# A change to a kernel

A Trainium2 kernel in Tile for eight cores. Each change is traced through the code before it is run; then its result is given, and at the end why.

## The inputs

From the reference program:

~~~python
D_MODEL = 2048
BATCH = 1
SEQ = 256
DEPTH = 1
PLE_DIM = 256
D_CONV = D_MODEL // 2
CONV_K = 3
D_REC = D_MODEL // 2
HG_HEAD_DIM = 128
HG_HEADS = D_REC // HG_HEAD_DIM
HG_VDIM = D_REC // HG_HEADS
CHUNK = 64
EPS = 1e-6
LB_FLOOR = 1e-30
IN_SPLITS = [D_CONV, D_CONV, D_CONV, D_CONV,
             D_REC, D_REC, D_REC, D_REC,
             D_MODEL, D_MODEL]
IN_COLS = sum(IN_SPLITS)
kernel_name = "hybrid_shortconv_hgrn2_gated_merge"
_drawn_inputs = setup_float32
def setup_float32(seed: int = 0) -> dict:
    key = jax.random.key(0)
    ks = jax.random.split(key, 16)
    f32 = jnp.float32
    nrm = lambda k, shp: jax.random.normal(k, shp, f32)
    return {
        "x": nrm(ks[0], (BATCH, SEQ, D_MODEL)),
        "p": nrm(ks[1], (DEPTH, BATCH, SEQ, PLE_DIM)),
        "norm_mix_g": 1.0 + 0.02 * nrm(ks[2], (DEPTH, D_MODEL)),
        "w_in": nrm(ks[3], (DEPTH, D_MODEL, IN_COLS)) * D_MODEL ** -0.5,
        "conv_w": nrm(ks[4], (DEPTH, CONV_K, D_CONV)) * CONV_K ** -0.5,
        "lb_param": 0.1 * nrm(ks[5], (DEPTH, D_REC)),
        "hg_norm_g": 1.0 + 0.02 * nrm(ks[6], (DEPTH, D_REC)),
        "w_a_out": nrm(ks[7], (DEPTH, D_CONV, D_MODEL)) * D_CONV ** -0.5,
        "w_b_out": nrm(ks[8], (DEPTH, D_REC, D_MODEL)) * D_REC ** -0.5,
        "w_o": nrm(ks[9], (DEPTH, D_MODEL, D_MODEL)) * D_MODEL ** -0.5,
        "ple_norm_g": 1.0 + 0.02 * nrm(ks[10], (DEPTH, D_MODEL)),
        "w_ple_gate": nrm(ks[11], (DEPTH, D_MODEL, D_MODEL)) * D_MODEL ** -0.5,
        "w_ple_proj": nrm(ks[12], (DEPTH, PLE_DIM, D_MODEL)) * PLE_DIM ** -0.5,
        "final_norm_g": 1.0 + 0.02 * nrm(ks[13], (D_MODEL,)),
    }
def setup_float32(seed=0):
    import zlib
    import numpy as np
    out = dict(_drawn_inputs(seed))
    spreads = {}
    factors = {'norm_mix_g': 4.066,
     'hg_norm_g': 64.0,
     'ple_norm_g': 64.0,
     'final_norm_g': 7.689,
     'p': 8.0,
     'w_ple_gate': 8.0,
     'w_ple_proj': 8.0}
    for name, (base, spread) in spreads.items():
        noise = np.random.default_rng([zlib.crc32(name.encode()), seed]).standard_normal(out[name].shape)
        drawn = base * np.exp(spread * noise) if base else spread * noise
        out[name] = __import__('jax').numpy.asarray(drawn.astype(out[name].dtype))
    for name, factor in factors.items():
        out[name] = (out[name] * factor).astype(out[name].dtype)
    return out
def setup_inputs():
    return {k: jnp.asarray(v).astype(jnp.bfloat16) for k, v in setup_float32(0).items()}
~~~

## The kernel

This version passes the check below.

~~~python
import ml_dtypes
import numpy as np
import concourse.bass as bass
from concourse import mybir
from concourse.kernels.custom_comms.operand import DstId, remote_transfer
from concourse.libnrt import PhysicalAddress, get_dma_mask_from_physical, logical_to_physical_core_id
FULL = ("core_a", "core_b", "hbm")
BF = mybir.dt.bfloat16
F32 = mybir.dt.float32
U8 = mybir.dt.uint8
ACTF = mybir.ActivationFunctionType
ALU = mybir.AluOpType
EPS = 1e-6
LEVELS = (0, 1, 2, 4, 8, 16, 32, 64)
def input_shard_spec():
    cols = (None, None, FULL)
    return {
        "w_a_out": cols,
        "w_b_out": cols,
        "w_o": cols,
        "w_ple_gate": cols,
        "w_ple_proj": cols,
        "conv_w": cols,
        "hg_norm_g": (None, FULL),
        "ple_norm_g": (None, FULL),
        "final_norm_g": (FULL,),
    }
def _constants():
    s = np.arange(128)[:, None]
    t = np.arange(128)[None, :]
    masks = []
    for b in LEVELS:
        if b == 0:
            mk = s == t
        else:
            mk = (s // (2 * b) == t // (2 * b)) & ((s // b) % 2 == 0) & ((t // b) % 2 == 1)
        masks.append(mk)
    return np.stack(masks, axis=1).astype(np.uint8)
def _engines(src, dst, taken, n):
    free = get_dma_mask_from_physical(src, dst) & ~taken
    mine = [e for e in range(16) if free >> e & 1][:n]
    assert len(mine) == n
    return sum(1 << e for e in mine)
def kernel(tc, ins, outs):
    nc = tc.nc
    out = outs[0]
    V, S, G, T, SP = nc.vector, nc.scalar, nc.gpsimd, nc.tensor, nc.sync
    masks_d = nc.inline_tensor(_constants().reshape(128, -1), name="hg_masks")
    ident_d = nc.inline_tensor(np.eye(128).astype(ml_dtypes.bfloat16), name="ident_bf")
    identf_d = nc.inline_tensor(np.eye(128).astype(np.float32), name="ident_f32")
    pid = SP.partition_id()
    with (
        tc.sbuf_pool(name="w", bufs=1) as wp,
        tc.sbuf_pool(name="act", bufs=1) as ap,
        tc.sbuf_pool(name="tmp", bufs=2) as tp,
        tc.psum_pool(name="ps", bufs=4) as pp,
    ):
        ya_all = ap.tile([128, 8, 256], BF, name="ya_all")
        yb_all = ap.tile([128, 8, 256], BF, name="yb_all")
        m_all = [ap.tile([128, 8, 2, 128], BF, name=f"m_all{h}") for h in range(2)]
        z_all = [ap.tile([128, 8, 2, 128], BF, name=f"z_all{h}") for h in range(2)]
        s_all = [ap.tile([128, 8, 1], F32, name=f"s_all{h}") for h in range(2)]
        o_all = [ap.tile([128, 8, 258], BF, name=f"o_all{h}") for h in range(2)]
        L = [ap.tile([128, 2, 256], F32, name=f"L{i}") for i in range(4)]
        shared = [*L, ya_all, yb_all, *m_all, *z_all, *s_all, *o_all]
        x0 = ins["x"][0]
        xtm = ap.tile([128, 2, 2048], BF, name="xtm")
        xv = x0.rearrange("(h p) d -> p h d", p=128)
        ident = wp.tile([128, 128], BF, name="ident")
        identf = wp.tile([128, 128], F32, name="identf")
        masks = wp.tile([128, len(LEVELS), 128], U8, name="masks")
        rows = ap.tile([32, 128], BF, name="rows")
        V.memset(rows[:], 0.0)
        S.dma_start(out=ident[:], in_=ident_d[:, :])
        S.dma_start(out=rows[0:16, :], in_=ins["norm_mix_g"][0].rearrange("(a p) -> a p", p=128))
        S.dma_start(out=rows[16:19, :], in_=ins["conv_w"][0])
        S.dma_start(out=rows[19:20, :], in_=ins["hg_norm_g"][:, :])
        S.dma_start(out=rows[20:22, :], in_=ins["ple_norm_g"][0].rearrange("(a p) -> a p", p=128))
        wiv = ins["w_in"][0].rearrange("(a p) n -> p a n", p=128)
        def wtile():
            return wp.tile([128, 8, 256], BF, name="wt", tag="wt", bufs=4)
        def pair_cols(s0, s1):
            return pid * 128 + (pid % 2) * ((s1 - s0) * 1024 - 128) + s0 * 1024
        phases = [pair_cols(4, 5), pair_cols(6, 7), pair_cols(0, 2), pair_cols(1, 3), pid * 256 + 8192, pid * 256 + 10240]
        wt = []
        def load_phase(ph, parts=1):
            for a in range(2):
                t = wtile()
                n = 8 // parts
                for j in range(parts):
                    SP.dma_start(out=t[:, j * n:(j + 1) * n, :],
                                 in_=wiv[:, 8 * a + j * n:8 * a + (j + 1) * n, bass.ds(phases[ph], 256)])
                wt.append(t)
        t0, t1 = wtile(), wtile()
        wt += [t0, t1]
        for c in range(4):
            SP.dma_start(out=xtm[:, :, c * 512:(c + 1) * 512], in_=xv[:, :, c * 512:(c + 1) * 512])
            t = wt[c // 2]
            SP.dma_start(out=t[:, (c % 2) * 4:(c % 2) * 4 + 4, :],
                         in_=wiv[:, 4 * c:4 * c + 4, bass.ds(phases[0], 256)])
        S.dma_start(out=identf[:], in_=identf_d[:, :])
        load_phase(1)
        S.dma_start(out=masks[:].rearrange("p l t -> p (l t)"), in_=masks_d[:, :])
        for ph in range(2, 6):
            load_phase(ph)
        xown = ap.tile([128, 2, 256], BF, name="xown")
        SP.dma_start(out=xown[:], in_=xv[:, :, bass.ds(pid * 256, 256)])
        w_a, w_b = wtile(), wtile()
        SP.dma_start(out=w_a[:], in_=ins["w_a_out"][0].rearrange("(a p) n -> p a n", p=128))
        SP.dma_start(out=w_b[:], in_=ins["w_b_out"][0].rearrange("(a p) n -> p a n", p=128))
        pt = ap.tile([128, 2, 256], BF, name="pt")
        SP.dma_start(out=pt[:], in_=ins["p"][0, 0].rearrange("(h p) d -> p h d", p=128))
        w_pr = wp.tile([128, 2, 256], BF, name="w_pr")
        SP.dma_start(out=w_pr[:], in_=ins["w_ple_proj"][0].rearrange("(a p) n -> p a n", p=128))
        g3 = wp.tile([128, 256], BF, name="g3")
        SP.dma_start(out=g3[:], in_=ins["final_norm_g"][:].partition_broadcast(128))
        w_o = wp.tile([128, 16, 256], BF, name="w_o")
        w_g = wp.tile([128, 16, 256], BF, name="w_g")
        def load_late(dst, src):
            v = ins[src][0].rearrange("(a p) n -> p a n", p=128)
            G.memset(dst[0:1, 0:16:8, 0:1], 0.0)
            for a in range(2):
                SP.dma_start(out=dst[:, a * 8:a * 8 + 8, :], in_=v[:, a * 8:a * 8 + 8, :])
        mhalf = wp.tile([128, 2], F32, name="mhalf")
        V.memset(mhalf[:], -0.5)
        ones_b = wp.tile([128, 128], BF, name="ones_b")
        V.memset(ones_b[:], 1.0)
        AT = ap.tile([128, 3, 128], BF, name="AT")
        V.memset(AT[:], 0.0)
        cu = ap.tile([128, 258], F32, name="cu")
        V.memset(cu[:, 0:2], 0.0)
        qbs = [ap.tile([128, 256], BF, name=f"qb{i}") for i in range(2)]
        kbs = [ap.tile([128, 256], BF, name=f"kb{i}") for i in range(2)]
        for t in (*qbs, *kbs):
            V.memset(t[:], 0.0)
        def psum(shape, dt=F32, tag="ps", bufs=4):
            return pp.tile(shape, dt, name=tag, tag=tag, bufs=bufs)
        with tc.collective(
            replica_groups=[list(range(8))], shared_outs=[t[:] for t in shared], sems=14
        ) as cc:
            sems = list(cc.sems)
            def gather(dst, src, pattern):
                sem = sems.pop(0)
                inc = cc.remote_dma_broadcast_einops(dst, src, remote_sem=sem, repeat=pattern)
                cc.wait_inc(sem, inc, acquire=[dst])
            def swap(dst, src):
                sem = sems.pop(0)
                for arm in tc.SwitchCoreId([mybir.EngineType.Pool], n=128):
                    r = arm.logical % 8
                    taken, ts = 0, []
                    for d in range(2):
                        ph = logical_to_physical_core_id(arm.logical - r % 2 + d, 0, trn_type="TRN2")
                        pa = PhysicalAddress.from_phys(ph)
                        mask = _engines(arm.pa.phys, ph, taken, 8)
                        taken |= mask
                        ts.append(remote_transfer(dst_ids=[DstId(rid=pa.rid, pnc=pa.pnc)], dma_engine_mask=mask,
                                                  remote_sem=sem.sem, src=src[:, d, :], dst=dst[:, r % 2, :]))
                    cc.remote_dma_fused(ts)
                cc.wait_inc(sem, 16, acquire=[dst])
            def rsqrt_mean(r, total, n):
                w = r.shape[1]
                V.tensor_scalar(r[:], total, 1.0 / n, EPS, ALU.mult, ALU.add)
                G.tensor_tensor(r[:], r[:], mhalf[:, 0:w], ALU.pow)
            def token_bcast(r, dst):
                for h in range(2):
                    T.matmul(dst[:, h * 128:(h + 1) * 128], r[:, h:h + 1].to_broadcast([128, 128]), identf[:],
                             start=True, stop=True)
            gp = psum([128, 32], BF, tag="tr", bufs=2)
            T.transpose(gp[:, 0:32], rows[:], ident[0:32, 0:32])
            gcol = wp.tile([128, 22], F32, name="gcol")
            V.tensor_copy(gcol[:], gp[:, 0:22])
            gbf = wp.tile([128, 16], BF, name="gbf")
            V.tensor_copy(gbf[:], gp[:, 0:16])
            xT = ap.tile([128, 16, 256], BF, name="xT")
            sqp = ap.tile([128, 2, 4], F32, name="sqp")
            def proj_part(ps, w, k0, k1, off):
                for k in range(k0, k1):
                    for d in range(2):
                        T.matmul(ps[d][:], w[:, k - off, d * 128:(d + 1) * 128], xT[:, k, :],
                                 start=(k == 0), stop=(k == 15))
            def x_chunk(c):
                for h in range(2):
                    junk = tp.tile([128, 512], BF, name="junk")
                    S.activation(junk[:], xtm[:, h, c * 512:(c + 1) * 512], ACTF.Square,
                                 accum_out=sqp[:, h, c:c + 1])
                tps = psum([128, 4, 256], BF, tag="tr", bufs=2)
                for kk in range(4):
                    for h in range(2):
                        T.transpose(tps[:, kk, h * 128:(h + 1) * 128],
                                    xtm[:, h, (4 * c + kk) * 128:(4 * c + kk + 1) * 128], ident[:])
                V.tensor_tensor(xT[:, 4 * c:4 * c + 4, :], tps[:],
                                gbf[:, 4 * c:4 * c + 4].unsqueeze(2).to_broadcast([128, 4, 256]), ALU.mult)
            ps = [psum([128, 256]) for _ in range(2)]
            x_chunk(0)
            for c in range(4):
                if c < 3:
                    x_chunk(c + 1)
                proj_part(ps, wt[c // 2], 4 * c, 4 * c + 4, (c // 2) * 8)
            r1 = ap.tile([128, 2], F32, name="r1")
            V.tensor_reduce(r1[:], sqp[:], mybir.AxisListType.X, ALU.add)
            rsqrt_mean(r1, r1[:], 2048)
            rps = psum([128, 256], F32, tag="tr", bufs=2)
            token_bcast(r1, rps)
            rbc = ap.tile([128, 256], F32, name="rbc")
            V.tensor_copy(rbc[:], rps[:])
            def f32t(name):
                return ap.tile([128, 256], F32, name=name)
            def scaled(ps, dst):
                V.tensor_tensor(dst, ps[:], rbc[:], ALU.mult)
            def pair_out(ps, i):
                u = tp.tile([128, 2, 256], F32, name="u")
                for d in range(2):
                    scaled(ps[d], u[:, d, :])
                swap(L[i][:], u)
            pair_out(ps, 0)
            Q, K, f, sq = f32t("Q"), f32t("K"), f32t("f"), f32t("sq")
            def level_mm(b):
                i = LEVELS.index(b) if b < 128 else len(LEVELS)
                qb, kb = qbs[i % 2], kbs[i % 2]
                if b == 0:
                    S.copy(qb[:], Q[:])
                    S.copy(kb[:], K[:])
                else:
                    def half(t, w):
                        return t[:].rearrange("p (n two b) -> p n two b", two=2, b=b)[:, :, w, :]
                    S.copy(half(qb, 1), half(Q, 1))
                    S.copy(half(kb, 0), half(K, 0))
                lp = psum([128, 2, 128], F32, tag="lv", bufs=2)
                yield
                if b < 128:
                    for tl in range(2):
                        sl = slice(tl * 128, tl * 128 + 128)
                        T.matmul(lp[:, tl, :], kb[:, sl], qb[:, sl], start=True, stop=True)
                    mk = masks[:, i, :].unsqueeze(1).to_broadcast([128, 2, 128])
                    V.copy_predicated(AT[:, 0:3:2, :], mk, lp[:])
                else:
                    T.matmul(lp[:, 0, :], kb[:, 0:128], qb[:, 128:256], start=True, stop=True)
                    V.tensor_copy(AT[:, 1, :], lp[:, 0, :])
            def hgrn():
                S.activation(f[:], L[0][:, 1, :], ACTF.Sigmoid)
                S.activation(sq[:], L[0][:, 0, :], ACTF.Sigmoid)
                S.activation(K[:], L[0][:, 1, :], ACTF.Sigmoid, scale=-1.0)
                V.tensor_tensor(Q[:], L[0][:, 0, :], sq[:], ALU.mult)
                V.tensor_scalar(f[:], f[:], 1e-30, None, ALU.add)
                pend = level_mm(0)
                next(pend)
                V.tensor_tensor(Q[:], Q[:], f[:], ALU.mult)
                Tb = f
                b = 1
                while True:
                    nxt = level_mm(b)
                    next(nxt)
                    if b < 128:
                        n = 128 // b
                        q4 = Q[:].rearrange("p (n two b) -> p n two b", two=2, b=b)
                        k4 = K[:].rearrange("p (n two b) -> p n two b", two=2, b=b)
                        tv = Tb[:].rearrange("p (n two) -> p n two", two=2)
                        V.tensor_tensor(q4[:, :, 1, :], q4[:, :, 1, :],
                                        tv[:, :, 0].unsqueeze(2).to_broadcast([128, n, b]), ALU.mult)
                        V.tensor_tensor(k4[:, :, 0, :], k4[:, :, 0, :],
                                        tv[:, :, 1].unsqueeze(2).to_broadcast([128, n, b]), ALU.mult)
                        if b < 64:
                            T2 = ap.tile([128, n], F32, name=f"T{2 * b}")
                            V.tensor_tensor(T2[:], tv[:, :, 0], tv[:, :, 1], ALU.mult)
                            Tb = T2
                    yield
                    for _ in pend:
                        pass
                    pend = nxt
                    if b == 128:
                        break
                    b *= 2
                yield
                for _ in pend:
                    pass
            hg = hgrn()
            def step(n=1):
                for _ in range(n):
                    next(hg, None)
            def phase(ph, steps):
                ps = [psum([128, 256]) for _ in range(2)]
                for c in range(4):
                    proj_part(ps, wt[2 * ph + c // 2], 4 * c, 4 * c + 4, (c // 2) * 8)
                    step(steps[c])
                return ps
            pair_out(phase(1, (0, 0, 0, 1)), 1)
            ps = phase(2, (1, 1, 1, 1))
            og = L[1][:, 1, :]
            vT = ap.tile([128, 256], BF, name="vT")
            S.copy(vT[:], L[1][:, 0, :])
            sog = f32t("sog")
            S.activation(sog[:], og, ACTF.Sigmoid)
            pair_out(ps, 2)
            vps = psum([128, 2, 128], BF, tag="tr", bufs=2)
            for h in range(2):
                T.transpose(vps[:, h, :], vT[:, h * 128:(h + 1) * 128], ident[:])
            vv = ap.tile([128, 2, 128], BF, name="vv")
            V.tensor_copy(vv[:], vps[:])
            V.scalar_tensor_tensor(sog[:], sog[:], gcol[:, 19:20], og, ALU.mult, ALU.mult)
            pair_out(phase(3, (1, 1, 1, 1)), 3)
            V.tensor_tensor(cu[:, 2:258], L[2][:, 0, :], L[2][:, 1, :], ALU.mult)
            cv = f32t("cv")
            V.tensor_scalar(cv[:], cu[:, 2:258], gcol[:, 18:19], None, ALU.mult)
            V.scalar_tensor_tensor(cv[:], cu[:, 1:257], gcol[:, 17:18], cv[:], ALU.mult, ALU.add)
            V.scalar_tensor_tensor(cv[:], cu[:, 0:256], gcol[:, 16:17], cv[:], ALU.mult, ALU.add)
            sg = ap.tile([128, 2, 2, 256], F32, name="sg")
            sza = f32t("sza")
            ya = ap.tile([128, 256], BF, name="ya")
            ps = phase(4, (1, 1, 1, 1))
            V.tensor_tensor(cv[:], cv[:], L[3][:, 0, :], ALU.mult)
            S.activation(sza[:], L[3][:, 1, :], ACTF.Sigmoid)
            V.tensor_tensor(sza[:], sza[:], L[3][:, 1, :], ALU.mult)
            V.tensor_tensor(ya[:], cv[:], sza[:], ALU.mult)
            gather(ya_all[:], ya[:], "R p t -> S p R t")
            load_late(w_o, "w_o")
            for c in range(2):
                scaled(ps[c], sg[:, 0, c, :])
            step(20)
            ops = psum([128, 256], F32, tag="lv", bufs=2)
            T.matmul(ops[:], vv[:, 0, :], AT[:, 0:2, :].rearrange("p a t -> p (a t)"), start=True, stop=False)
            T.matmul(ops[:, 128:256], vv[:, 1, :], AT[:, 2, :], start=False, stop=True)
            osq = ap.tile([128, 256], BF, name="osq")
            S.activation(osq[:], ops[:], ACTF.Square)
            ps = [psum([128, 256]) for _ in range(2)]
            proj_part(ps, wt[10], 0, 4, 0)
            sps = psum([128, 2], F32, tag="tr", bufs=2)
            for h in range(2):
                T.matmul(sps[:, h:h + 1], osq[:, h * 128:(h + 1) * 128], ones_b[:, 0:1], start=True, stop=True)
            ro = ap.tile([128, 2], F32, name="ro")
            rsqrt_mean(ro, sps[:], 128)
            proj_part(ps, wt[10], 4, 8, 0)
            proj_part(ps, wt[11], 8, 10, 8)
            bps = psum([128, 256], F32, tag="tr", bufs=2)
            token_bcast(ro, bps)
            rst = f32t("rst")
            V.tensor_tensor(rst[:], bps[:], sog[:], ALU.mult)
            yb = ap.tile([128, 256], BF, name="yb")
            V.tensor_tensor(yb[:], ops[:], rst[:], ALU.mult)
            gather(yb_all[:], yb[:], "R p t -> S p R t")
            load_late(w_g, "w_ple_gate")
            proj_part(ps, wt[11], 10, 16, 8)
            for c in range(2):
                S.activation(sg[:, 0, c, :], sg[:, 0, c, :], ACTF.Sigmoid)
            for c in range(2):
                scaled(ps[c], sg[:, 1, c, :])
                S.activation(sg[:, 1, c, :], sg[:, 1, c, :], ACTF.Sigmoid)
            xTo = ap.tile([128, 2, 256], F32, name="xTo")
            xps = psum([128, 2, 256], BF, tag="tr", bufs=2)
            pps = psum([128, 2, 256], BF, tag="tr", bufs=2)
            for c in range(2):
                for h in range(2):
                    T.transpose(xps[:, c, h * 128:(h + 1) * 128], xown[:, h, c * 128:(c + 1) * 128], ident[:])
                    T.transpose(pps[:, c, h * 128:(h + 1) * 128], pt[:, h, c * 128:(c + 1) * 128], ident[:])
            V.tensor_copy(xTo[:], xps[:])
            xTg = ap.tile([128, 2, 256], F32, name="xTg")
            for c in range(2):
                V.tensor_scalar(xTg[:, c, :], xTo[:, c, :], gcol[:, 20 + c:21 + c], None, ALU.mult)
            pT = ap.tile([128, 2, 256], BF, name="pT")
            V.tensor_copy(pT[:], pps[:])
            pj = ap.tile([128, 2, 256], F32, name="pj")
            for h in range(2):
                ps = psum([128, 256])
                for c in range(2):
                    T.matmul(ps[:], pT[:, c, h * 128:(h + 1) * 128], w_pr[:, c, :], start=(c == 0), stop=(c == 1))
                S.copy(pj[:, h, :], ps[:])
            for h in range(2):
                ts = slice(h * 128, h * 128 + 128)
                pa = psum([128, 2, 128])
                for c in range(2):
                    for k in range(8):
                        T.matmul(pa[:, c, :], w_a[:, k, c * 128:(c + 1) * 128], ya_all[:, k, ts],
                                 start=(k == 0), stop=(k == 7))
                pb = psum([128, 2, 128])
                for c in range(2):
                    for k in range(8):
                        T.matmul(pb[:, c, :], w_b[:, k, c * 128:(c + 1) * 128], yb_all[:, k, ts],
                                 start=(k == 0), stop=(k == 7))
                ma = tp.tile([128, 2, 128], F32, name="ma")
                V.tensor_tensor(ma[:], pa[:], sg[:, 0, :, ts], ALU.mult)
                mb = tp.tile([128, 2, 128], F32, name="mb")
                V.tensor_tensor(mb[:], pb[:], sg[:, 1, :, ts], ALU.mult)
                m = tp.tile([128, 2, 128], BF, name="m")
                V.tensor_tensor(m[:], ma[:], mb[:], ALU.add)
                gather(m_all[h][:], m[:], "R p c t -> S p R c t")
            x2t = ap.tile([128, 2, 256], F32, name="x2t")
            for h in range(2):
                ts = slice(h * 128, h * 128 + 128)
                ps = psum([128, 2, 128])
                for c in range(2):
                    for k in range(16):
                        T.matmul(ps[:, c, :], w_o[:, k, c * 128:(c + 1) * 128], m_all[h][:, k // 2, k % 2, :],
                                 start=(k == 0), stop=(k == 15))
                z = tp.tile([128, 2, 128], BF, name="z")
                for c in range(2):
                    V.scalar_tensor_tensor(z[:, c, :], ps[:, c, :], gcol[:, 20 + c:21 + c], xTg[:, c, ts],
                                           ALU.mult, ALU.add)
                gather(z_all[h][:], z[:], "R p c t -> S p R c t")
                x2 = tp.tile([128, 2, 128], F32, name="x2")
                V.tensor_tensor(x2[:], ps[:], xTo[:, :, ts], ALU.add)
                xt = psum([128, 2, 128], F32, tag="tr", bufs=2)
                for c in range(2):
                    T.transpose(xt[:, c, :], x2[:, c, :], identf[:])
                V.tensor_copy(x2t[:, h, :], xt[:].rearrange("p c t -> p (c t)"))
                s2 = tp.tile([128, 1], F32, name="s2")
                j2 = tp.tile([128, 256], BF, name="j2")
                S.activation(j2[:], xt[:].rearrange("p c t -> p (c t)"), ACTF.Square, accum_out=s2[:])
                gather(s_all[h][:], s2[:], "R p o -> S p R o")
            for h in range(2):
                r2 = tp.tile([128, 1], F32, name="r2")
                V.tensor_reduce(r2[:], s_all[h][:].rearrange("p r o -> p o r"), mybir.AxisListType.X, ALU.add)
                rsqrt_mean(r2, r2[:], 2048)
                ps = psum([128, 256])
                for k in range(16):
                    T.matmul(ps[:], z_all[h][:, k // 2, k % 2, :], w_g[:, k, :], start=(k == 0), stop=(k == 15))
                gt = tp.tile([128, 256], F32, name="gt")
                S.activation(gt[:], ps[:], ACTF.Sigmoid, scale=r2[:])
                V.tensor_tensor(gt[:], gt[:], pj[:, h, :], ALU.mult)
                x3 = tp.tile([128, 256], F32, name="x3")
                V.tensor_tensor(x3[:], gt[:], x2t[:, h, :], ALU.add)
                z3 = tp.tile([128, 258], BF, name="z3")
                V.tensor_tensor(z3[:, 0:256], x3[:], g3[:], ALU.mult)
                j3 = tp.tile([128, 256], BF, name="j2")
                s3 = tp.tile([128, 1], F32, name="s2")
                S.activation(j3[:], x3[:], ACTF.Square, accum_out=s3[:])
                V.tensor_copy(z3[:, 256:257], s3[:])
                V.tensor_tensor(z3[:, 257:258], s3[:], z3[:, 256:257], ALU.subtract)
                gather(o_all[h][:], z3[:], "R p d -> S p R d")
            for h in range(2):
                r3 = tp.tile([128, 1], F32, name="r3")
                V.tensor_reduce(r3[:], o_all[h][:, :, 256:258], mybir.AxisListType.XY, ALU.add)
                rsqrt_mean(r3, r3[:], 2048)
                of = tp.tile([128, 8, 256], BF, name="of")
                V.tensor_scalar(of[:], o_all[h][:, :, 0:256], r3[:], None, ALU.mult)
                SP.dma_start(out=out[0, h * 128:(h + 1) * 128, :], in_=of[:].rearrange("p r d -> p (r d)"))
~~~

## The check

Each version is built for the chip and then run in the instruction-level simulator with its race detector on. The run must end, and the outputs must be finite and agree with the reference within bounds. A version can fail by a data race, a semaphore race, a deadlock, NaN or inf, wrong values, a read of memory that it has not written, or a refusal by the build. The simulator fills memory that was never written with NaN and refuses most reads of bytes that still belong to an earlier tile. Tile gives a tile its slot at its first write; tiles of one tag take their slots in the order in which the code first writes them, while other ready work may be reordered; a deadlock over slots is found when the kernel is built. The race detector takes semaphore waits and drains, with what follows from them, as order. Queue order serves between TensorE's matmuls and transposes, except in the row-tile case below; on another engine it does not order a compute instruction's write after an earlier compute instruction's read, whatever the distance. It also counts as data races, when nothing orders them, two engines on one PSUM bank and 32-partition quadrant, reads included; two matmuls from different row tiles of one tiling mode into one bank and quadrant; and two Pool instructions in which different Q7 cores both read or both write the same 16 partitions, the cores being counted from each operand's start partition. A wait on an engine's compute instruction covers its earlier compute instructions. Most reads of SBUF or PSUM bytes last written under another tensor's name are refused, padding included.

## Change 1, to the kernel above

~~~diff
--- before.py
+++ after.py
@@ -57,25 +57,28 @@
     ):
         ya_all = ap.tile([128, 8, 256], BF, name="ya_all")
         yb_all = ap.tile([128, 8, 256], BF, name="yb_all")
-        m_all = [ap.tile([128, 8, 2, 128], BF, name=f"m_all{h}") for h in range(2)]
+        m_all = [ap.tile([128, 8, 2, 64], BF, name=f"m_all{h}") for h in range(4)]
         z_all = [ap.tile([128, 8, 2, 128], BF, name=f"z_all{h}") for h in range(2)]
         s_all = [ap.tile([128, 8, 1], F32, name=f"s_all{h}") for h in range(2)]
-        o_all = [ap.tile([128, 8, 258], BF, name=f"o_all{h}") for h in range(2)]
+        o_all = [ap.tile([128, 8, 256], BF, name=f"o_all{h}") for h in range(2)]
+        t_all = [ap.tile([128, 8, 1], F32, name=f"t_all{h}") for h in range(2)]
         L = [ap.tile([128, 2, 256], F32, name=f"L{i}") for i in range(4)]
-        shared = [*L, ya_all, yb_all, *m_all, *z_all, *s_all, *o_all]
+        shared = [*L, ya_all, yb_all, *m_all, *z_all, *s_all, *o_all, *t_all]
         x0 = ins["x"][0]
         xtm = ap.tile([128, 2, 2048], BF, name="xtm")
         xv = x0.rearrange("(h p) d -> p h d", p=128)
         ident = wp.tile([128, 128], BF, name="ident")
         identf = wp.tile([128, 128], F32, name="identf")
         masks = wp.tile([128, len(LEVELS), 128], U8, name="masks")
+        grow = ap.tile([16, 128], BF, name="grow")
+        S.dma_start(out=grow[:], in_=ins["norm_mix_g"][0].rearrange("(a p) -> a p", p=128))
+        S.dma_start(out=ident[:], in_=ident_d[:, :])
+        warm = ap.tile([128, 256], BF, name="warm")
+        V.memset(warm[:], 0.0)
+        wact = ap.tile([128, 1], F32, name="wact")
+        S.activation(wact[:], warm[:, 0:1], ACTF.Sigmoid)
         rows = ap.tile([32, 128], BF, name="rows")
         V.memset(rows[:], 0.0)
-        S.dma_start(out=ident[:], in_=ident_d[:, :])
-        S.dma_start(out=rows[0:16, :], in_=ins["norm_mix_g"][0].rearrange("(a p) -> a p", p=128))
-        S.dma_start(out=rows[16:19, :], in_=ins["conv_w"][0])
-        S.dma_start(out=rows[19:20, :], in_=ins["hg_norm_g"][:, :])
-        S.dma_start(out=rows[20:22, :], in_=ins["ple_norm_g"][0].rearrange("(a p) -> a p", p=128))
         wiv = ins["w_in"][0].rearrange("(a p) n -> p a n", p=128)
         def wtile():
             return wp.tile([128, 8, 256], BF, name="wt", tag="wt", bufs=4)
@@ -98,28 +101,26 @@
             t = wt[c // 2]
             SP.dma_start(out=t[:, (c % 2) * 4:(c % 2) * 4 + 4, :],
                          in_=wiv[:, 4 * c:4 * c + 4, bass.ds(phases[0], 256)])
-        S.dma_start(out=identf[:], in_=identf_d[:, :])
+        SP.dma_start(out=identf[:], in_=identf_d[:, :])
         load_phase(1)
-        S.dma_start(out=masks[:].rearrange("p l t -> p (l t)"), in_=masks_d[:, :])
-        for ph in range(2, 6):
-            load_phase(ph)
+        SP.dma_start(out=rows[0:3, :], in_=ins["conv_w"][0])
+        SP.dma_start(out=rows[3:4, :], in_=ins["hg_norm_g"][:, :])
+        SP.dma_start(out=rows[4:6, :], in_=ins["ple_norm_g"][0].rearrange("(a p) -> a p", p=128))
+        SP.dma_start(out=masks[:].rearrange("p l t -> p (l t)"), in_=masks_d[:, :])
+        pt = ap.tile([128, 2, 256], BF, name="pt")
+        w_pr = wp.tile([128, 2, 256], BF, name="w_pr")
+        g3 = wp.tile([128, 256], BF, name="g3")
         xown = ap.tile([128, 2, 256], BF, name="xown")
-        SP.dma_start(out=xown[:], in_=xv[:, :, bass.ds(pid * 256, 256)])
-        w_a, w_b = wtile(), wtile()
-        SP.dma_start(out=w_a[:], in_=ins["w_a_out"][0].rearrange("(a p) n -> p a n", p=128))
-        SP.dma_start(out=w_b[:], in_=ins["w_b_out"][0].rearrange("(a p) n -> p a n", p=128))
-        pt = ap.tile([128, 2, 256], BF, name="pt")
-        SP.dma_start(out=pt[:], in_=ins["p"][0, 0].rearrange("(h p) d -> p h d", p=128))
-        w_pr = wp.tile([128, 2, 256], BF, name="w_pr")
-        SP.dma_start(out=w_pr[:], in_=ins["w_ple_proj"][0].rearrange("(a p) n -> p a n", p=128))
-        g3 = wp.tile([128, 256], BF, name="g3")
-        SP.dma_start(out=g3[:], in_=ins["final_norm_g"][:].partition_broadcast(128))
+        w_a = wp.tile([128, 8, 256], BF, name="w_a")
+        w_b = wp.tile([128, 8, 256], BF, name="w_b")
         w_o = wp.tile([128, 16, 256], BF, name="w_o")
         w_g = wp.tile([128, 16, 256], BF, name="w_g")
-        def load_late(dst, src):
+        def after(dst, src):
+            V.tensor_copy(dst, src)
+        def load_late(dst, src, gate, nk):
             v = ins[src][0].rearrange("(a p) n -> p a n", p=128)
-            G.memset(dst[0:1, 0:16:8, 0:1], 0.0)
-            for a in range(2):
+            for a in range(nk):
+                after(dst[0:1, a * 8, 0:1], gate)
                 SP.dma_start(out=dst[:, a * 8:a * 8 + 8, :], in_=v[:, a * 8:a * 8 + 8, :])
         mhalf = wp.tile([128, 2], F32, name="mhalf")
         V.memset(mhalf[:], -0.5)
@@ -136,7 +137,7 @@
         def psum(shape, dt=F32, tag="ps", bufs=4):
             return pp.tile(shape, dt, name=tag, tag=tag, bufs=bufs)
         with tc.collective(
-            replica_groups=[list(range(8))], shared_outs=[t[:] for t in shared], sems=14
+            replica_groups=[list(range(8))], shared_outs=[t[:] for t in shared], sems=20
         ) as cc:
             sems = list(cc.sems)
             def gather(dst, src, pattern):
@@ -165,10 +166,26 @@
                 for h in range(2):
                     T.matmul(dst[:, h * 128:(h + 1) * 128], r[:, h:h + 1].to_broadcast([128, 128]), identf[:],
                              start=True, stop=True)
-            gp = psum([128, 32], BF, tag="tr", bufs=2)
-            T.transpose(gp[:, 0:32], rows[:], ident[0:32, 0:32])
-            gcol = wp.tile([128, 22], F32, name="gcol")
-            V.tensor_copy(gcol[:], gp[:, 0:22])
+            def to_root(h, z, st):
+                sem = sems.pop(0)
+                for arm in tc.SwitchCoreId([mybir.EngineType.Pool], n=128):
+                    r = arm.logical % 8
+                    ph = logical_to_physical_core_id(arm.logical - r, 0, trn_type="TRN2")
+                    pa = PhysicalAddress.from_phys(ph)
+                    m0 = _engines(arm.pa.phys, ph, 0, 7)
+                    m1 = _engines(arm.pa.phys, ph, m0, 1)
+                    dst = [DstId(rid=pa.rid, pnc=pa.pnc)]
+                    cc.remote_dma_fused([
+                        remote_transfer(dst_ids=dst, dma_engine_mask=m0, remote_sem=sem.sem, src=z[:], dst=o_all[h][:, r, :]),
+                        remote_transfer(dst_ids=dst, dma_engine_mask=m1, remote_sem=sem.sem, src=st[:], dst=t_all[h][:, r, :]),
+                    ])
+                    if r == 0:
+                        cc.wait_inc(sem, 64, acquire=[o_all[h][:], t_all[h][:]])
+            wps = psum([128, 256], F32, tag="lv", bufs=2)
+            for _ in range(11):
+                T.matmul(wps[:], warm[:, 0:128], warm[:], start=True, stop=True)
+            gp = psum([128, 16], BF, tag="tr", bufs=2)
+            T.transpose(gp[:, 0:16], grow[:], ident[0:16, 0:16])
             gbf = wp.tile([128, 16], BF, name="gbf")
             V.tensor_copy(gbf[:], gp[:, 0:16])
             xT = ap.tile([128, 16, 256], BF, name="xT")
@@ -212,7 +229,25 @@
                 for d in range(2):
                     scaled(ps[d], u[:, d, :])
                 swap(L[i][:], u)
-            pair_out(ps, 0)
+                return u
+            u0 = pair_out(ps, 0)
+            rp = psum([128, 32], BF, tag="tr", bufs=2)
+            T.transpose(rp[:, 0:32], rows[:], ident[0:32, 0:32])
+            gcol = wp.tile([128, 6], F32, name="gcol")
+            V.tensor_copy(gcol[:], rp[:, 0:6])
+            t4 = wtile()
+            after(t4[0:1, 0, 0:1], u0[0:1, 1, 0:1])
+            wt.append(t4)
+            SP.dma_start(out=t4[:], in_=wiv[:, 0:8, bass.ds(phases[2], 256)])
+            t5 = wtile()
+            wt.append(t5)
+            SP.dma_start(out=t5[:], in_=wiv[:, 8:16, bass.ds(phases[2], 256)])
+            for ph in range(3, 6):
+                load_phase(ph)
+            SP.dma_start(out=xown[:], in_=xv[:, :, bass.ds(pid * 256, 256)])
+            SP.dma_start(out=pt[:], in_=ins["p"][0, 0].rearrange("(h p) d -> p h d", p=128))
+            SP.dma_start(out=w_pr[:], in_=ins["w_ple_proj"][0].rearrange("(a p) n -> p a n", p=128))
+            SP.dma_start(out=g3[:], in_=ins["final_norm_g"][:].partition_broadcast(128))
             Q, K, f, sq = f32t("Q"), f32t("K"), f32t("f"), f32t("sq")
             def level_mm(b):
                 i = LEVELS.index(b) if b < 128 else len(LEVELS)
@@ -296,13 +331,13 @@
                 T.transpose(vps[:, h, :], vT[:, h * 128:(h + 1) * 128], ident[:])
             vv = ap.tile([128, 2, 128], BF, name="vv")
             V.tensor_copy(vv[:], vps[:])
-            V.scalar_tensor_tensor(sog[:], sog[:], gcol[:, 19:20], og, ALU.mult, ALU.mult)
+            V.scalar_tensor_tensor(sog[:], sog[:], gcol[:, 3:4], og, ALU.mult, ALU.mult)
             pair_out(phase(3, (1, 1, 1, 1)), 3)
             V.tensor_tensor(cu[:, 2:258], L[2][:, 0, :], L[2][:, 1, :], ALU.mult)
             cv = f32t("cv")
-            V.tensor_scalar(cv[:], cu[:, 2:258], gcol[:, 18:19], None, ALU.mult)
-            V.scalar_tensor_tensor(cv[:], cu[:, 1:257], gcol[:, 17:18], cv[:], ALU.mult, ALU.add)
-            V.scalar_tensor_tensor(cv[:], cu[:, 0:256], gcol[:, 16:17], cv[:], ALU.mult, ALU.add)
+            V.tensor_scalar(cv[:], cu[:, 2:258], gcol[:, 2:3], None, ALU.mult)
+            V.scalar_tensor_tensor(cv[:], cu[:, 1:257], gcol[:, 1:2], cv[:], ALU.mult, ALU.add)
+            V.scalar_tensor_tensor(cv[:], cu[:, 0:256], gcol[:, 0:1], cv[:], ALU.mult, ALU.add)
             sg = ap.tile([128, 2, 2, 256], F32, name="sg")
             sza = f32t("sza")
             ya = ap.tile([128, 256], BF, name="ya")
@@ -312,7 +347,8 @@
             V.tensor_tensor(sza[:], sza[:], L[3][:, 1, :], ALU.mult)
             V.tensor_tensor(ya[:], cv[:], sza[:], ALU.mult)
             gather(ya_all[:], ya[:], "R p t -> S p R t")
-            load_late(w_o, "w_o")
+            load_late(w_a, "w_a_out", ya[0:1, 0:1], 1)
+            load_late(w_b, "w_b_out", ya[0:1, 0:1], 1)
             for c in range(2):
                 scaled(ps[c], sg[:, 0, c, :])
             step(20)
@@ -337,7 +373,7 @@
             yb = ap.tile([128, 256], BF, name="yb")
             V.tensor_tensor(yb[:], ops[:], rst[:], ALU.mult)
             gather(yb_all[:], yb[:], "R p t -> S p R t")
-            load_late(w_g, "w_ple_gate")
+            load_late(w_o, "w_o", yb[0:1, 0:1], 2)
             proj_part(ps, wt[11], 10, 16, 8)
             for c in range(2):
                 S.activation(sg[:, 0, c, :], sg[:, 0, c, :], ACTF.Sigmoid)
@@ -345,90 +381,105 @@
                 scaled(ps[c], sg[:, 1, c, :])
                 S.activation(sg[:, 1, c, :], sg[:, 1, c, :], ACTF.Sigmoid)
             xTo = ap.tile([128, 2, 256], F32, name="xTo")
-            xps = psum([128, 2, 256], BF, tag="tr", bufs=2)
-            pps = psum([128, 2, 256], BF, tag="tr", bufs=2)
-            for c in range(2):
+            xTg = ap.tile([128, 2, 256], F32, name="xTg")
+            pT = ap.tile([128, 2, 256], BF, name="pT")
+            pj = ap.tile([128, 2, 256], F32, name="pj")
+            def own_columns():
+                xps = psum([128, 2, 256], BF, tag="tr", bufs=2)
+                pps = psum([128, 2, 256], BF, tag="tr", bufs=2)
+                for c in range(2):
+                    for h in range(2):
+                        T.transpose(xps[:, c, h * 128:(h + 1) * 128], xown[:, h, c * 128:(c + 1) * 128], ident[:])
+                        T.transpose(pps[:, c, h * 128:(h + 1) * 128], pt[:, h, c * 128:(c + 1) * 128], ident[:])
+                S.copy(xTo[:], xps[:])
+                S.copy(pT[:], pps[:])
+                for c in range(2):
+                    G.tensor_scalar(xTg[:, c, :], xTo[:, c, :], gcol[:, 4 + c:5 + c], None, ALU.mult)
+            def proj_p():
                 for h in range(2):
-                    T.transpose(xps[:, c, h * 128:(h + 1) * 128], xown[:, h, c * 128:(c + 1) * 128], ident[:])
-                    T.transpose(pps[:, c, h * 128:(h + 1) * 128], pt[:, h, c * 128:(c + 1) * 128], ident[:])
-            V.tensor_copy(xTo[:], xps[:])
-            xTg = ap.tile([128, 2, 256], F32, name="xTg")
-            for c in range(2):
-                V.tensor_scalar(xTg[:, c, :], xTo[:, c, :], gcol[:, 20 + c:21 + c], None, ALU.mult)
-            pT = ap.tile([128, 2, 256], BF, name="pT")
-            V.tensor_copy(pT[:], pps[:])
-            pj = ap.tile([128, 2, 256], F32, name="pj")
-            for h in range(2):
-                ps = psum([128, 256])
-                for c in range(2):
-                    T.matmul(ps[:], pT[:, c, h * 128:(h + 1) * 128], w_pr[:, c, :], start=(c == 0), stop=(c == 1))
-                S.copy(pj[:, h, :], ps[:])
-            for h in range(2):
-                ts = slice(h * 128, h * 128 + 128)
-                pa = psum([128, 2, 128])
+                    ps = psum([128, 256])
+                    for c in range(2):
+                        T.matmul(ps[:], pT[:, c, h * 128:(h + 1) * 128], w_pr[:, c, :], start=(c == 0), stop=(c == 1))
+                    S.copy(pj[:, h, :], ps[:])
+            own_columns()
+            for h in range(4):
+                ts = slice(h * 64, h * 64 + 64)
+                pa = psum([128, 2, 64])
                 for c in range(2):
                     for k in range(8):
                         T.matmul(pa[:, c, :], w_a[:, k, c * 128:(c + 1) * 128], ya_all[:, k, ts],
                                  start=(k == 0), stop=(k == 7))
-                pb = psum([128, 2, 128])
+                pb = psum([128, 2, 64])
                 for c in range(2):
                     for k in range(8):
                         T.matmul(pb[:, c, :], w_b[:, k, c * 128:(c + 1) * 128], yb_all[:, k, ts],
                                  start=(k == 0), stop=(k == 7))
-                ma = tp.tile([128, 2, 128], F32, name="ma")
+                ma = tp.tile([128, 2, 64], F32, name="ma")
                 V.tensor_tensor(ma[:], pa[:], sg[:, 0, :, ts], ALU.mult)
-                mb = tp.tile([128, 2, 128], F32, name="mb")
+                mb = tp.tile([128, 2, 64], F32, name="mb")
                 V.tensor_tensor(mb[:], pb[:], sg[:, 1, :, ts], ALU.mult)
-                m = tp.tile([128, 2, 128], BF, name="m")
+                m = tp.tile([128, 2, 64], BF, name="m", bufs=4)
                 V.tensor_tensor(m[:], ma[:], mb[:], ALU.add)
                 gather(m_all[h][:], m[:], "R p c t -> S p R c t")
+                if h == 0:
+                    load_late(w_g, "w_ple_gate", m[0:1, 0, 0:1], 2)
+            proj_p()
+            x2T = ap.tile([128, 2, 256], F32, name="x2T")
             x2t = ap.tile([128, 2, 256], F32, name="x2t")
+            r2s = []
+            for q in range(4):
+                h = q // 2
+                ts = slice(q * 64, q * 64 + 64)
+                ps = psum([128, 2, 64])
+                for c in range(2):
+                    for k in range(16):
+                        T.matmul(ps[:, c, :], w_o[:, k, c * 128:(c + 1) * 128], m_all[q][:, k // 2, k % 2, :],
+                                 start=(k == 0), stop=(k == 15))
+                z = tp.tile([128, 2, 64], BF, name="z", bufs=4)
+                for c in range(2):
+                    V.scalar_tensor_tensor(z[:, c, :], ps[:, c, :], gcol[:, 4 + c:5 + c], xTg[:, c, ts],
+                                           ALU.mult, ALU.add)
+                gather(z_all[h][:, :, :, (q % 2) * 64:(q % 2) * 64 + 64], z[:], "R p c t -> S p R c t")
+                V.tensor_tensor(x2T[:, :, ts], ps[:], xTo[:, :, ts], ALU.add)
+                if q % 2:
+                    xt = psum([128, 2, 128], F32, tag="tr", bufs=2)
+                    for c in range(2):
+                        T.transpose(xt[:, c, :], x2T[:, c, h * 128:(h + 1) * 128], identf[:])
+                    s2 = tp.tile([128, 1], F32, name="s2")
+                    j2 = tp.tile([128, 256], BF, name="j2")
+                    S.activation(j2[:], xt[:].rearrange("p c t -> p (c t)"), ACTF.Square, accum_out=s2[:])
+                    V.tensor_copy(x2t[:, h, :], xt[:].rearrange("p c t -> p (c t)"))
+                    gather(s_all[h][:], s2[:], "R p o -> S p R o")
+                    r2 = tp.tile([128, 1], F32, name="r2")
+                    V.tensor_reduce(r2[:], s_all[h][:].rearrange("p r o -> p o r"), mybir.AxisListType.X, ALU.add)
+                    rsqrt_mean(r2, r2[:], 2048)
+                    r2s.append(r2)
             for h in range(2):
-                ts = slice(h * 128, h * 128 + 128)
-                ps = psum([128, 2, 128])
-                for c in range(2):
+                x3 = tp.tile([128, 256], F32, name="x3")
+                z3 = tp.tile([128, 256], BF, name="z3")
+                gt = tp.tile([128, 256], F32, name="gt")
+                s3 = tp.tile([128, 2], F32, name="s3")
+                for n in range(2):
+                    cs = slice(n * 128, n * 128 + 128)
+                    ps = psum([128, 128])
                     for k in range(16):
-                        T.matmul(ps[:, c, :], w_o[:, k, c * 128:(c + 1) * 128], m_all[h][:, k // 2, k % 2, :],
+                        T.matmul(ps[:], z_all[h][:, k // 2, k % 2, :], w_g[:, k, cs],
                                  start=(k == 0), stop=(k == 15))
-                z = tp.tile([128, 2, 128], BF, name="z")
-                for c in range(2):
-                    V.scalar_tensor_tensor(z[:, c, :], ps[:, c, :], gcol[:, 20 + c:21 + c], xTg[:, c, ts],
-                                           ALU.mult, ALU.add)
-                gather(z_all[h][:], z[:], "R p c t -> S p R c t")
-                x2 = tp.tile([128, 2, 128], F32, name="x2")
-                V.tensor_tensor(x2[:], ps[:], xTo[:, :, ts], ALU.add)
-                xt = psum([128, 2, 128], F32, tag="tr", bufs=2)
-                for c in range(2):
-                    T.transpose(xt[:, c, :], x2[:, c, :], identf[:])
-                V.tensor_copy(x2t[:, h, :], xt[:].rearrange("p c t -> p (c t)"))
-                s2 = tp.tile([128, 1], F32, name="s2")
-                j2 = tp.tile([128, 256], BF, name="j2")
-                S.activation(j2[:], xt[:].rearrange("p c t -> p (c t)"), ACTF.Square, accum_out=s2[:])
-                gather(s_all[h][:], s2[:], "R p o -> S p R o")
-            for h in range(2):
-                r2 = tp.tile([128, 1], F32, name="r2")
-                V.tensor_reduce(r2[:], s_all[h][:].rearrange("p r o -> p o r"), mybir.AxisListType.X, ALU.add)
-                rsqrt_mean(r2, r2[:], 2048)
-                ps = psum([128, 256])
-                for k in range(16):
-                    T.matmul(ps[:], z_all[h][:, k // 2, k % 2, :], w_g[:, k, :], start=(k == 0), stop=(k == 15))
-                gt = tp.tile([128, 256], F32, name="gt")
-                S.activation(gt[:], ps[:], ACTF.Sigmoid, scale=r2[:])
-                V.tensor_tensor(gt[:], gt[:], pj[:, h, :], ALU.mult)
-                x3 = tp.tile([128, 256], F32, name="x3")
-                V.tensor_tensor(x3[:], gt[:], x2t[:, h, :], ALU.add)
-                z3 = tp.tile([128, 258], BF, name="z3")
-                V.tensor_tensor(z3[:, 0:256], x3[:], g3[:], ALU.mult)
-                j3 = tp.tile([128, 256], BF, name="j2")
-                s3 = tp.tile([128, 1], F32, name="s2")
-                S.activation(j3[:], x3[:], ACTF.Square, accum_out=s3[:])
-                V.tensor_copy(z3[:, 256:257], s3[:])
-                V.tensor_tensor(z3[:, 257:258], s3[:], z3[:, 256:257], ALU.subtract)
-                gather(o_all[h][:], z3[:], "R p d -> S p R d")
+                    S.activation(gt[:, cs], ps[:], ACTF.Sigmoid, scale=r2s[h][:])
+                    V.tensor_tensor(gt[:, cs], gt[:, cs], pj[:, h, cs], ALU.mult)
+                    V.tensor_tensor(x3[:, cs], gt[:, cs], x2t[:, h, cs], ALU.add)
+                    V.tensor_tensor(z3[:, cs], x3[:, cs], g3[:, cs], ALU.mult)
+                    j3 = tp.tile([128, 128], BF, name="j3")
+                    S.activation(j3[:], x3[:, cs], ACTF.Square, accum_out=s3[:, n:n + 1])
+                st = tp.tile([128, 1], F32, name="st")
+                V.tensor_tensor(st[:], s3[:, 0:1], s3[:, 1:2], ALU.add)
+                to_root(h, z3, st)
             for h in range(2):
                 r3 = tp.tile([128, 1], F32, name="r3")
-                V.tensor_reduce(r3[:], o_all[h][:, :, 256:258], mybir.AxisListType.XY, ALU.add)
+                V.tensor_reduce(r3[:], t_all[h][:].rearrange("p r o -> p o r"), mybir.AxisListType.X, ALU.add)
                 rsqrt_mean(r3, r3[:], 2048)
                 of = tp.tile([128, 8, 256], BF, name="of")
-                V.tensor_scalar(of[:], o_all[h][:, :, 0:256], r3[:], None, ALU.mult)
-                SP.dma_start(out=out[0, h * 128:(h + 1) * 128, :], in_=of[:].rearrange("p r d -> p (r d)"))
+                for n in range(2):
+                    V.tensor_scalar(of[:, 4 * n:4 * n + 4, :], o_all[h][:, 4 * n:4 * n + 4, :], r3[:], None, ALU.mult)
+                    (SP if n == 0 else S).dma_start(out=out[0, h * 128:(h + 1) * 128, n * 1024:(n + 1) * 1024],
+                                 in_=of[:, 4 * n:4 * n + 4, :].rearrange("p r d -> p (r d)"))
~~~

### Trace

1. Hunks in order.
 - `m_all` becomes four [128,8,2,64] tiles, `o_all` loses two columns, and `t_all` (two F32 [128,8,1]) joins `shared`.
 - `grow`, `warm` and `wact` are new. `rows` is filled 0:3, 3:4, 4:6 from SP.
 - The phase 2..5 loads move behind `pair_out(ps, 0)`. `w_a` and `w_b` leave tag `wt`.
 - `load_late` gains `gate` and `nk`. `sems=20`.
 - `to_root` is added, with 11 warm matmuls in tag `lv`. `gcol` shrinks to 6 columns.
 - `own_columns` evacuates on ScalarE and GpSimd.
 - The merge and w_o loops run in quarters. `r2` moves into the w_o loop.
 - The gate matmul is split into two 128-column halves. The tail reads `t_all` and stores from SP and S.

2. Constants. `grow` is [16,128]. Its transpose gives [128,16] against `ident[0:16, 0:16]`, and `gbf` copies all 16 columns. The count is even, so no half word is left unpaired. `rows` has its memset on all 32 partitions before the three DMAs overwrite rows 0..5, so `rp` reads only written data. Row 0..2 is conv_w, 3 is hg_norm_g, 4..5 is ple_norm_g. The old 16, 17, 18, 19, 20+c become 0, 1, 2, 3, 4+c, and every use is changed: `gcol[:, 2:3]` pairs with `cu[:, 2:258]`, `gcol[:, 0:1]` with `cu[:, 0:256]`. The mapping is right.

3. Warm-up. `warm` is memset before both `S.activation(wact...)` and the matmuls. `wps` is [128,256] F32, 1 KiB, one bank. Banks remain ps 4, tr 2, lv 2, eight in all. All 11 matmuls are TensorE with `start=True`, and nobody reads the result. The next `lv` tiles are `lp`, whose matmul begins with `start=True`, so stale `has_written` bits do not matter.

4. Could the `wt` ring deadlock? Tiles: t0,t1 phase 0; t2,t3 phase 1; then t4. The first write of t4 is `after(t4[0:1, 0, 0:1], u0[0:1, 1, 0:1])`, on VectorE, after `u0` is made from phase 0's PSUM. The t0 slot is freed by phase 0's matmuls, already required for `u0`. t5 needs t1, same phase. t6,t7 (phase 3) need t2,t3, read by phase 1, whose loads were issued earlier on SP. t10,t11 need t6,t7, phase 3. SP then issues xown, pt, w_pr and g3, whose first readers come after phase 5. `identf`, `masks` and `rows` are loaded before the blocked loads. No wait turns back on itself.

5. Gates. `after(dst[0:1, a * 8, 0:1], gate)` is [1,1] to [1,1]: `ya[0:1, 0:1]`, `yb[0:1, 0:1]`, `m[0:1, 0, 0:1]`. For w_a and w_b, nk=1 covers 8 blocks; for w_o and w_g, nk=2 writes at 0 and 8 and loads 0:8 and 8:16. The DMA overwrites the gate element, an output-after-output dependency on the tile that is tracked. w_g's gate hangs on m of h=0, and w_g is first read after all w_o work; m does not depend on w_g. No cycle.

6. Operand legality in `own_columns`. `S.copy(xTo[:], xps[:])` reads bf16 PSUM, allowed at element alignment, and writes F32 SBUF. `G.tensor_scalar(xTg...)` takes xTo, gcol and xTg, all SBUF, with a [128,1] F32 scalar. Every core keeps its own 16 partitions, and the write of gcol is long past. GpSimd touches no PSUM.

7. Quarters. `ts` is 0:64, 64:128, 128:192, 192:256. `pa` [128,2,64] has two groups in one bank, but group c=0 is closed (k=7) before c=1's `start=True` clears bits, so its data stays. w_o's q=0..3 reads `m_all[q][:, k // 2, k % 2, :]`, with k=15 giving core 7, c 1. `z` goes to `z_all[h]` columns 0:64 for q=0,2 and 64:128 for q=1,3. These are disjoint bytes on separate semaphores, and both waits acquire their slices before the gate matmul reads 128 columns. `x2T[:, c, h*128:(h+1)*128]` is transposed only when q is 1 or 3, after both quarters. The tile `ps` has two VectorE readers and frees normally.

8. Semaphores popped: swaps 4, ya and yb 2, m 4, z 4, s 2, `to_root` 2, total 18 of 20. None is shared.

9. Does moving `r2` into the loop tie cores together wrongly? At q=1 VectorE waits on s_all[0], needing every core's s2 for tokens 0..127. Each core makes its s2 before that wait, from m_all[0], m_all[1] and w_o. No core needs a later product of another. `r2s` holds two `r2` tiles, bufs 2, both live. This is progress-safe.

10. `to_root` counts. In `swap` a core receives one transfer from each of two senders, 8 engines each, and waits for 16: one count per engine. In `to_root` core 0 receives 7 + 1 = 8 per sender, 8 senders, 64. `wait_inc(sem, 64, ...)` agrees, and only the full total passes it. Shapes: z3 [128,256] to `o_all[h][:, r, :]`, st [128,1] to `t_all[h][:, r, :]`. Whether 8 engines are free on every route to core 0, and how 128 partitions divide over 7, is in helper code not printed; the Trainium skill does not say for this remote transfer.

11. What do cores 1..7 do? `if r == 0:` guards the wait, and no one sends into their `o_all` or `t_all`. Yet `V.tensor_reduce(r3[:], t_all[h]...)` and the scale of `o_all` are unconditional. Those cores therefore read bytes nothing wrote. On core 0 all rows arrive, the block's wait precedes VectorE's reads, and its output is complete. Whether cores 1..7 are judged depends on the output comparison, whose lines are not printed. This is an exposed place, not closed by any line. The name `to_root` and the arm-only wait show a design in which core 0 alone carries the result.

12. Could core 0 hang? It waits inside Pool for h=0, while others do not wait and send h=0 and h=1. Core 0's own send precedes its wait. Data for h=1 lands in a separate tile and semaphore.

13. The final halves: n=0,1, `cs` 0:128 and 128:256. `s3[:, n:n+1]` are both filled before `st`. `z3` is fully written before the send. r3 = sum of 8 stats over 2048, the same quantity as before, now in F32. The stores cover out columns 0:1024 and 1024:2048, matching blocks 0..3 and 4..7 of `of`. The S store waits on its VectorE half.

14. Space: w_a and w_b add 8 KiB and the small tiles a few more, with the total far below 208 KiB.

15. Weighing. Index, slot, semaphore and gating changes all close on printed lines. The riskiest new access is the unconditional read of `t_all` and `o_all`: on core 0 it closes by `cc.wait_inc(sem, 64, acquire=[o_all[h][:], t_all[h][:]])`. On cores 1..7 it stays open, and would show as NaN or as an unwritten read if those cores are judged. The forecast is a pass by a moderate margin, with that as the main doubt.

Verdict before the run: it passes the check (chance of passing: 62 in 100).

### Result

The version read memory that it had not written, or went out of bounds.

~~~text
concourse.bass_interp.WorkerFailure: Worker process crashed during simulation: 2 (exit code 1), 3 (exit code 1)
Worker 2 raised RuntimeError: Attempt to read data for sbuf tensor t_all0_120 (id: 18) accessed memory that's uninitialized
(The other workers' errors are in this exception's `raised`, and on stderr.)
~~~

## Trying a fix

Step 11 found this: `t_all0_120` is `t_all[0]`, first read by the unguarded `V.tensor_reduce` into `r3`; workers 2 and 3 are likely cores other than the root. All eight store `out`, so `gather` must deliver both `z3` and `st` to every core.

~~~diff
--- before.py
+++ after.py
@@ -167,19 +167,4 @@
                     T.matmul(dst[:, h * 128:(h + 1) * 128], r[:, h:h + 1].to_broadcast([128, 128]), identf[:],
                              start=True, stop=True)
-            def to_root(h, z, st):
-                sem = sems.pop(0)
-                for arm in tc.SwitchCoreId([mybir.EngineType.Pool], n=128):
-                    r = arm.logical % 8
-                    ph = logical_to_physical_core_id(arm.logical - r, 0, trn_type="TRN2")
-                    pa = PhysicalAddress.from_phys(ph)
-                    m0 = _engines(arm.pa.phys, ph, 0, 7)
-                    m1 = _engines(arm.pa.phys, ph, m0, 1)
-                    dst = [DstId(rid=pa.rid, pnc=pa.pnc)]
-                    cc.remote_dma_fused([
-                        remote_transfer(dst_ids=dst, dma_engine_mask=m0, remote_sem=sem.sem, src=z[:], dst=o_all[h][:, r, :]),
-                        remote_transfer(dst_ids=dst, dma_engine_mask=m1, remote_sem=sem.sem, src=st[:], dst=t_all[h][:, r, :]),
-                    ])
-                    if r == 0:
-                        cc.wait_inc(sem, 64, acquire=[o_all[h][:], t_all[h][:]])
             wps = psum([128, 256], F32, tag="lv", bufs=2)
             for _ in range(11):
@@ -474,5 +459,6 @@
                 st = tp.tile([128, 1], F32, name="st")
                 V.tensor_tensor(st[:], s3[:, 0:1], s3[:, 1:2], ALU.add)
-                to_root(h, z3, st)
+                gather(o_all[h][:], z3[:], "R p d -> S p R d")
+                gather(t_all[h][:], st[:], "R p o -> S p R o")
             for h in range(2):
                 r3 = tp.tile([128, 1], F32, name="r3")
~~~

Every core now receives all eight rows of `o_all[h]` and `t_all[h]`, and each `gather` acquires its tile before the reads for `r3` and `of`. The four calls replace two semaphores: swaps 4, ya and yb 2, m 4, z 4, s 2, tail 4, exactly the 20 of `sems=20`. Both patterns fit shapes already used. The remaining risk is a race elsewhere that the crash hid. Chance of passing: 86 in 100.

The patched version passed the check.

The pass confirms that delivering both tiles to every core ends the unwritten read; the patched version was not run on a chip. It does not show whether cores 1 to 7 are judged. The cause's "`gather` must deliver" is too strong: the refusal asks only that no core read bytes that were never written there. The patch cures the fault and gives up the single-root send, the 7 and 1 engine split and the one semaphore per half; `t_all` and its F32 sums stay.

## Why change 1 failed

The check refuses most reads of bytes that this core never had written, whether or not its output is compared; that rule comes from the check and the message. Before the change, `gather(o_all[h][:], ...)` filled the buffer on each core, so the tail needed no guard.

On a chip, core 0's values come from all eight senders and do not use the unwritten bytes. Cores 1 to 7 would store leftovers to their outputs. Likely checker only, for the result on core 0; not run on a chip.

The trace in hindsight. Step 11 found the place and then dropped it: "Whether cores 1..7 are judged depends on the output comparison". That was the wrong question, since this unwritten read is refused whatever becomes of the output. The step even wrote "not closed by any line", yet step 15 forecast a pass.

Step 12 has core 0 waiting "inside Pool". `cc.wait_inc` without `block_collective=True` holds no engine; it delays the later accesses of `o_all[h]` and `t_all[h]`. Past the join, the largest count over the arms, 64, is what a dependent waits for on any core. On cores 1 to 7 no sender supplies it; the join pads their arms up to it. The wait is therefore met there without any data, and the reads go on, which fits a message of an uninitialized read and not a hang. In the patched version each core announces its own count and each gets the data.

Step 1 has `own_columns` evacuate on ScalarE and GpSimd; the two `S.copy` calls alone read PSUM, and `G.tensor_scalar` reads `xTo` in SBUF, as step 6 says. Step 7 counts two VectorE readers of the w_o `ps`; there are three instructions, two `V.scalar_tensor_tensor` and one `V.tensor_tensor`, and its conclusion stands.

To carry over. When an exchange that filled a buffer on every core is narrowed to one receiving core, list the reads of that buffer that still run on the other cores. For each, find what writes those bytes there, be it a local instruction or a remote transfer, or keep that core from making the read. Under this check most unwritten reads fail even where the output is not compared.
